# A change to a kernel

A Trainium2 kernel in raw Bass. Each change is traced through the code before it is run; then its result is given, and at the end why.

## The inputs

From the reference program:

~~~python
D_MODEL = 1024
BATCH = 1
SEQ = 512
DEPTH = 1
DEC_BATCH = 1
DEC_SEQ = 32
PAST_LEN = 256
CHUNK = 64
Q_BLOCK = 128
HG_HEADS = 4
HG_KDIM = 128
HG_VDIM = 128
HG_WIDTH = HG_HEADS * HG_KDIM
FOX_HEADS = 8
FOX_HEAD_DIM = 64
FOX_WIDTH = FOX_HEADS * FOX_HEAD_DIM
MIX_WIDTH = HG_WIDTH + FOX_WIDTH
IN_SPLITS = [HG_WIDTH, 2 * HG_WIDTH, 3 * HG_WIDTH, 4 * HG_WIDTH,
             4 * HG_WIDTH + FOX_WIDTH, 4 * HG_WIDTH + 2 * FOX_WIDTH, 4 * HG_WIDTH + 3 * FOX_WIDTH]
IN_COLS = 4 * HG_WIDTH + 3 * FOX_WIDTH + FOX_HEADS
N_EXPERTS = 16
N_GROUPS = 4
EXPERTS_PER_GROUP = N_EXPERTS // N_GROUPS
TOP_K = 2
D_EXPERT = 512
N_MOD = 6
FOX_F_BIAS_INIT = 3.0
EPS = 1e-6
kernel_name = 'hybrid_hgrn2_fox_moe_stream_step'
_drawn_inputs = setup_inputs
def setup_inputs(seed: int = 0) -> dict:
    key = jax.random.key(seed)
    ks = jax.random.split(key, 24)
    f32 = jnp.float32
    def nrm(k, shape, scale=1.0):
        return jax.random.normal(k, shape, f32) * scale
    d_in = D_MODEL ** -0.5
    return {
        'x_prompt': nrm(ks[0], (BATCH, SEQ, D_MODEL)),
        'x_sample': nrm(ks[1], (DEC_BATCH, DEC_SEQ, D_MODEL)),
        'cache_fox_k': nrm(ks[2], (DEPTH, DEC_BATCH, PAST_LEN, FOX_HEADS, FOX_HEAD_DIM)),
        'cache_fox_v': nrm(ks[3], (DEPTH, DEC_BATCH, PAST_LEN, FOX_HEADS, FOX_HEAD_DIM)),
        'cache_fox_logf': jax.nn.log_sigmoid(FOX_F_BIAS_INIT + nrm(ks[4], (DEPTH, DEC_BATCH, PAST_LEN, FOX_HEADS))),
        'state_hgrn': nrm(ks[5], (DEPTH, DEC_BATCH, HG_HEADS, HG_KDIM, HG_VDIM), 0.5),
        'c_prompt': nrm(ks[6], (BATCH, D_MODEL)),
        'c_sample': nrm(ks[7], (DEC_BATCH, D_MODEL)),
        'norm_mix_gain': 1.0 + nrm(ks[8], (DEPTH, D_MODEL), 0.02),
        'norm_ffn_gain': 1.0 + nrm(ks[9], (DEPTH, D_MODEL), 0.02),
        'w_ada': nrm(ks[10], (DEPTH, D_MODEL, N_MOD * D_MODEL), 0.5 * d_in),
        'b_ada': nrm(ks[11], (DEPTH, N_MOD * D_MODEL), 0.02),
        'w_in': nrm(ks[12], (DEPTH, D_MODEL, IN_COLS), d_in),
        'hg_lower_bounds': nrm(ks[13], (DEPTH, HG_WIDTH), 0.1),
        'hg_norm_gain': 1.0 + nrm(ks[14], (DEPTH, HG_WIDTH), 0.02),
        'fox_f_bias': FOX_F_BIAS_INIT + nrm(ks[15], (DEPTH, FOX_HEADS), 0.1),
        'fox_out_gain': 1.0 + nrm(ks[16], (DEPTH, FOX_WIDTH), 0.02),
        'w_out': nrm(ks[17], (DEPTH, MIX_WIDTH, D_MODEL), MIX_WIDTH ** -0.5),
        'w_router': nrm(ks[18], (D_MODEL, N_EXPERTS), d_in),
        'b_router': nrm(ks[19], (N_EXPERTS,), 0.01),
        'w_exp_gate': nrm(ks[20], (DEPTH, N_EXPERTS, D_MODEL, D_EXPERT), d_in),
        'w_exp_up': nrm(ks[21], (DEPTH, N_EXPERTS, D_MODEL, D_EXPERT), d_in),
        'w_exp_down': nrm(ks[22], (DEPTH, N_EXPERTS, D_EXPERT, D_MODEL), D_EXPERT ** -0.5),
        'final_norm_gain': 1.0 + nrm(ks[23], (D_MODEL,), 0.02),
    }
def setup_inputs(seed=0):
    import zlib
    import numpy as np
    out = dict(_drawn_inputs(seed))
    spreads = {}
    factors = {'state_hgrn': 8.0,
     'hg_norm_gain': 28.959,
     'fox_out_gain': 16.862,
     'final_norm_gain': 8.467,
     'norm_ffn_gain': 4.035}
    for name, (base, spread) in spreads.items():
        noise = np.random.default_rng([zlib.crc32(name.encode()), seed]).standard_normal(out[name].shape)
        drawn = base * np.exp(spread * noise) if base else spread * noise
        out[name] = jnp.asarray(drawn.astype(out[name].dtype))
    for name, factor in factors.items():
        out[name] = (out[name] * factor).astype(out[name].dtype)
    return out
~~~

## The kernel

This version passes the check below. Parts that the changes do not touch are left out, as marked.

~~~python
from contextlib import ExitStack
import concourse.bass as bass
from concourse import mybir
F32 = mybir.dt.float32
I32 = mybir.dt.int32
ALU = mybir.AluOpType
ACT = mybir.ActivationFunctionType
AX = mybir.AxisListType
P = 128
D = 1024
KT = D // P
SEQ, NDEC, PAST = 512, 32, 256
TOK = SEQ + NDEC
HALF = TOK // 2
NTILE = 5
ROWS = [P] * 4 + [NDEC]
HGH, HW = 4, 512
FH, FD = 8, 64
# ... lines 19 to 27 stand in the diff
NEG = -1e30
def wide(ap):
    return ap.unsqueeze(2).broadcast_to([P, NTILE, NE])
def levels(n):
    return [i for i, half in enumerate(LEVELS) if 2 * half <= n]
def bcast(ap, parts):
    return ap.partition_broadcast(parts)
def build(nc, a, out):
    ctx = ExitStack()
    with ctx:
        def sb(name, shape, dt=F32):
            return ctx.enter_context(nc.sbuf_tensor(name, shape, dt))
        def sem(name):
            return ctx.enter_context(nc.semaphore(name))
        W = sb("weights", [P, 12 * SLOT])
        x = sb("x", [P, NTILE, D])
        hT = sb("hT", [P, KT, TOK])
        R = sb("R", [P, 18560])
        ident = sb("ident", [P, P])
        cpad = sb("cpad", [P, KT, 32])
        st = sb("stats", [P, 160])
        bank = [ctx.enter_context(nc.psum_tensor(f"bank{i}", [P, 512], F32)) for i in range(8)]
        def view(t, off, *shape):
            n = 1
            for s in shape:
                n *= s
            v = t[:, off:off + n]
            if len(shape) == 2:
                v = v.rearrange("p (a b) -> p a b", b=shape[1])
            if len(shape) == 3:
                v = v.rearrange("p (a b c) -> p a b c", b=shape[1], c=shape[2])
            return v
# ... lines 60 to 84 left out
        ip, it, ix = (view(W, WA + 6144 + 32 * n, 32).bitcast(I32) for n in range(3))
# ... lines 86 to 125 left out
        h2_d = dram("h2_d", (TOK, D))
        y_d = dram("y_d", (2 * TOK, D))
# ... lines 128 to 158 left out
        for step, after in reversed(list(zip(range(-1, NTILE), (1, 4, 6, 8, 10, 11)))):
# ... lines 160 to 210 left out
        rank, before, last = {}, {}, {}
# ... lines 212 to 219 left out
        def taken(eng, name):
            who, n = rank[name]
            eng.wait_ge(read_out[who], n)
        order = {"act": [], "dve": []}
        def read(eng, name, ins):
            assert rank[name] == (eng, len(order[eng]) + 1), name
            order[eng].append(name)
            ins.then_inc(read_out[eng], 1)
# ... lines 228 to 282 left out
        s_rd = sem("routing_ready")
# ... lines 284 to 287 left out
        def vlink(dve, ins):
            steps["dve"] += 1
            ins.then_inc(s_dv, 1)
            dve.wait_ge(s_dv, steps["dve"])
# ... lines 292 to 317 left out
        for r, first in enumerate(("hT00", "hf00", "fk0")):
            for k in range(KT):
                lastuse[f"ada{r}_{k}"] = first if k < (2 if r == 0 else 4) else f"ada{r}"
# ... lines 321 to 330 left out
            eng.wait_ge(s_w[s], value)
        def wslot(name, width):
            s, _, n, _ = loads[name]
# ... lines 334 to 360 stand in the diff
        msk6 = view(R, 5904, NTILE + 1, NE)
        msk = msk6[:, 0:NTILE, :]
        cmps = [view(R, 320 * n, NTILE * NG, EPG, EPG) for n in range(2)]
        before4 = view(R, T0 + 160, EPG, EPG)
        gts = view(R, T0 + 240, NTILE, NE)
        t80 = [view(R, T0 + 320 + 80 * n, NTILE, NE) for n in range(6)]
        g20 = [view(R, T0 + 800 + 20 * n, NTILE, NG) for n in range(8)]
        brt = view(R, T0 + 960, NE)
        s5 = [view(R, T0 + 992 + 8 * n, NTILE) for n in range(6)]
        gA, gB = view(R, T0 + 912, NTILE), view(R, T0 + 920, NTILE)
        tri = view(R, T0 + 1072, P)
        ones = view(R, T0 + 1200, P)
# ... lines 373 to 393 stand in the diff
        fing = view(hflat, 2 * D, D)
        jk = view(hflat, 3 * D, D)
        s_ya = [sem(f"y_rows_in{i}") for i in range(NTILE)]
        s_ph3 = sem("final_in")
        s_ga = sem("higher_output_gated")
        s_gated = sem("combined_and_gated")
        s_comb = sem("residual_added")
# ... lines 401 to 413 stand in the diff
            dst = wexp(par)[piece // 2]
            src = (wg, wu, wd)[piece // 2][:, bass.ds(e, 1), :, :].rearrange("p o k f -> p (o k) f")
            ks = dst.shape[1] // 2
            ks = slice((piece % 2) * ks, (piece % 2 + 1) * ks)
            sp.dma_start(dst[:, ks, :], src[:, ks, :]).then_inc(s_we[par][place % 2], 16)
# ... lines 419 to 423 left out
        def _(sp):
# ... lines 425 to 429 left out
            for name, _, _ in ring:
# ... lines 431 to 441 left out
                elif name.startswith("wo"):
                    k = int(name[2])
                    sp.dma_start(wslot(name, D), w_out[:, 2 * k:2 * k + 2, :]).then_inc(s_w[s], 16)
# ... lines 445 to 447 left out
            def first_pieces(e, places, pieces):
                for place, piece in zip(places, pieces):
                    load_piece(sp, e, place, e, piece, recent.pop(0))
                    recent.append((s_we[e][place % 2], 16 * (place // 2 + 1)))
# ... lines 452 to 458 left out
            sp.wait_ge(s_x2, 2 * NTILE)
            first_pieces(1, (2, 3), (2, 3))
# ... lines 461 to 467 stand in the diff
                sp.dma_start(gateF[0:n, gi, :], bcast(mod_d[gi, 5 * D:6 * D], n)).then_inc(s_ph3, 16)
            sp.dma_start(fing, bcast(a["final_norm_gain"], P)).then_inc(s_ph3, 16)
            sp.wait_ge(s_rd, 1)
            def next_expert(par, e, uses):
# ... lines 472 to 481 stand in the diff
                    else:
                        before = (s_we[par][piece % 2], uses * 48 + 16 * (piece // 2))
                    load_piece(sp, par, piece, e, piece, before)
            with sp.Fori(1, NE // 3) as three:
# ... lines 486 to 494 stand in the diff
                sp.dma_start(yb[i][0:n, :], y_d[TOK + i * P:TOK + i * P + n, :]).then_inc(s_ya[i], 16)
            for i in range(NTILE):
# ... lines 497 to 508 left out
        def _(pool):
# ... lines 510 to 512 left out
            plink(pool, g.memset(ident[:], 0.0))
            g.affine_select(ident[:], ident[:], [[-1, P]], ALU.not_equal, 1.0, base=0,
                            channel_multiplier=1).then_inc(s_ident, 1)
            g.memset(cpad[:], 0.0).then_inc(s_cpad, 1)
            g.iota(ip, [[0, 32]], base=0, channel_multiplier=1)
            g.iota(it, [[1, 32]], base=0, channel_multiplier=0).then_inc(s_iota, 1)
# ... lines 519 to 537 left out
            for h in range(HGH):
                taken(pool, f"hq{h}1")
                g.tensor_scalar(qs[:, h, :], qs[:, h, :], float(P) ** -0.5, None, ALU.mult).then_inc(s_qs, 1)
# ... lines 541 to 593 left out
            def mask_future(q):
                blk = ckB[:, :, q * P:(q + 1) * P] if q < 4 else ckS[0:NDEC, :, PAST:]
                g.affine_select(blk, blk, [[0, FH], [-1, ROWS[q]]], ALU.is_ge, NEG, base=0,
                                channel_multiplier=1).then_inc(s_mask, 1)
# ... lines 598 to 617 left out
            for gi in range(2):
                n = P if gi == 0 else NDEC
                pool.dma_start(mod1[0:n, gi, :], bcast(mod_d[gi, SLOT:2 * SLOT], n)).then_inc(s_mod1, 16)
                pool.dma_start(mod2[0:n, gi, :], bcast(mod_d[gi, 4 * D:5 * D], n)).then_inc(s_mod1, 16)
            pool.dma_start(ngain, bcast(a["norm_ffn_gain"][0], P)).then_inc(s_mod1, 16)
            for n, q in enumerate(QT[1:]):
# ... lines 624 to 629 left out
            plink(pool, g.memset(tri, 1.0))
            g.affine_select(tri, tri, [[1, P]], ALU.is_gt, 0.0, base=0, channel_multiplier=-1)
# ... lines 632 to 638 stand in the diff
                       allow_small_or_imprecise_dtypes=True)
                ins = g.iota(entry[:, c * NTILE:(c + 1) * NTILE, 1], [[P, NTILE]], base=(c - 8) * TOK, channel_multiplier=1,
                             allow_small_or_imprecise_dtypes=True)
            ins.then_inc(s_rc, 1)
            def residual(i):
                n = ROWS[i]
                pool.wait_ge(s_x[i], 32)
                for c in range(2):
                    taken(pool, f"y{i}{c if i < 4 else 0}")
                    xs = x[0:n, i, c * 512:(c + 1) * 512]
                    g.tensor_tensor(xs, xs, gt[c][0:n, :], ALU.add).then_inc(s_x2, 1)
            def shift_h2(i):
                n, gi = ROWS[i], i // 4
                pool.wait_ge(s_h2a, i + 1)
                g.tensor_tensor(h2[i][0:n, :], h2[i][0:n, :], mod1[0:n, gi, D:2 * D], ALU.add).then_inc(s_h2, 1)
                pool.wait_ge(s_h2, i + 1)
                pool.dma_start(h2_d[i * P:i * P + n, :], h2[i][0:n, :]).then_inc(s_h2w[i % 2], 16)
# ... lines 656 to 658 left out
                shift_h2(i - 1)
            shift_h2(3)
# ... lines 661 to 699 stand in the diff
                g.tensor_tensor(x[0:n, i, :], x[0:n, i, :], ya[i][0:n, :], ALU.add).then_inc(s_comb, 1)
        @block.scalar
        def _(act):
            A = nc.scalar
            filled(act, "cT")
            act.wait_ge(s_cpad, 1)
            A.copy(gainT, bank[0][:, 16:24])
            read("act", "cT", A.activation(cpad[:, :, 0:2].rearrange("p k g -> p g k"),
                                           bank[0][:, 0:16].rearrange("p (g k) -> p g k", g=2), ACT.Silu))
            act.wait_ge(s_ident, 1)
            for i in range(NTILE):
# ... lines 711 to 714 left out
                A.activation(h1[0][0:n, :], x[0:n, i, :], ACT.Square, accum_out=st[0:n, i:i + 1]).then_inc(s_ss, 1)
            for i in range(NTILE):
                n = ROWS[i]
                for c in range(2):
                    filled(act, f"hT{i}{c}")
                    read("act", f"hT{i}{c}", A.copy(hT[:, 4 * c:4 * c + 4, i * P:i * P + n],
# ... lines 721 to 742 left out
            for h in range(HGH):
# ... lines 744 to 746 left out
                A.activation(ex, ex, ACT.Ln, bias=1.0).then_inc(s_ln, 1)
                act.wait_ge(s_kx, h + 1)
                A.activation(kk[:, h, :], fr, ACT.Exp).then_inc(s_kk, 1)
# ... lines 750 to 763 left out
            def exp_levels(i):
                n = ROWS[i]
                for lv in levels(n):
                    seen["lv"] += 1
                    act.wait_ge(s_lv, seen["lv"])
                    A.activation(X[i % 2][:, lv, :, 0:n], X[i % 2][:, lv, :, 0:n], ACT.Exp).then_inc(s_le, 1)
            def exp_ends(i):
                n = ROWS[i]
                act.wait_ge(s_ke, i + 1)
                A.activation(E[i % 2][:, :, 0:n], bb[:, :, i * P:i * P + n], ACT.Exp).then_inc(s_le, 1)
                A.activation(kE[i % 2][:, :, 0:n], kE[i % 2][:, :, 0:n], ACT.Exp).then_inc(s_le, 1)
# ... lines 775 to 777 left out
            A.activation(ssel[0:8, 0:TOK], ssel[0:8, 0:TOK], ACT.Ln, bias=1.0).then_inc(s_ln, 1)
# ... lines 779 to 803 left out
            def fox_squares(n_q):
# ... lines 805 to 809 left out
                A.activation(osq[0:n, :], foxo[0:n, q, :], ACT.Square, accum_out=st[0:n, 80 + n_q:81 + n_q]).then_inc(s_fq, 1)
# ... lines 811 to 838 left out
            for i in range(NTILE):
# ... lines 840 to 843 left out
                read("act", f"m{i}0", A.copy(hT[:, 0:4, i * P:i * P + n],
                                             bank[(0, 2)[i % 2]][:, :].rearrange("p (k t) -> p k t", k=4)[:, :, 0:n]))
            def square_x2(i):
                n = ROWS[i]
                act.wait_ge(s_x2, 2 * i + 2)
                A.activation(h2[i][0:n, :], x[0:n, i, :], ACT.Square, accum_out=st[0:n, 90 + i:91 + i]).then_inc(s_x2q, 1)
            def h2_turned(i):
# ... lines 851 to 853 left out
                for c in range(2):
                    filled(act, f"r{i}{c}")
                    read("act", f"r{i}{c}", A.copy(h2T[i % 2][:, 4 * c:4 * c + 4, 0:n],
# ... lines 857 to 859 left out
            for i in range(NTILE):
                h2_turned(i)
                if i + 2 < NTILE:
# ... lines 863 to 893 stand in the diff
                A.activation(ya[i][0:n, :], ya[i][0:n, :], ACT.Copy, scale=gA[0:n, i:i + 1]).then_inc(s_ga, 1)
            gate_a(0)
            gate_a(1)
            gate_a(2)
            for i in range(NTILE):
# ... lines 899 to 904 left out
                A.activation(jk[0:n, :], x[0:n, i, :], ACT.Square, accum_out=st[0:n, 100 + i:101 + i]).then_inc(s_fsq, 1)
        def route(dve, V):
            vlink(dve, V.memset(prb, 0.0))
            filled(dve, "lg")
            lb = bank[2][:, 0:NTILE * NE].rearrange("p (n e) -> p n e", e=NE)
            vlink(dve, V.tensor_copy(prb[:, 0:4, :], lb[:, 0:4, :]))
            read("dve", "lg", V.tensor_copy(prb[0:NDEC, 4, :], lb[0:NDEC, 4, :]))
# ... lines 912 to 920 left out
            def ranks(values, rk):
                n = values.shape[1]
                greater, equal = (c[:, 0:n] for c in cmps)
                other, own = (values.unsqueeze(d).broadcast_to([P, n, EPG, EPG]) for d in (2, 3))
                V.tensor_tensor(greater, other, own, ALU.is_gt)
                vlink(dve, V.tensor_tensor(equal, other, own, ALU.is_equal))
                vlink(dve, V.tensor_tensor(equal, equal, before4.unsqueeze(1).broadcast_to([P, n, EPG, EPG]), ALU.mult))
                vlink(dve, V.tensor_tensor(greater, greater, equal, ALU.add))
                vlink(dve, V.tensor_reduce(rk, greater, AX.X, ALU.add))
# ... lines 930 to 935 left out
            vlink(dve, V.tensor_reduce(g20[1].rearrange("p n g -> p (n g)"), t80[1].rearrange(fours, j=EPG), AX.X, ALU.add))
            ranks(g20[1], g20[2])
            vlink(dve, V.tensor_scalar(g20[3], g20[2], 0.0, None, ALU.is_equal))
            vlink(dve, V.tensor_tensor(msk4, msk4, g20[3].rearrange("p n g -> p (n g)").unsqueeze(2).broadcast_to([P, NTILE * NG, EPG]), ALU.mult))
            vlink(dve, V.memset(msk[32:64, 4, :], 0.0))
            V.memset(msk[64:128, 4, :], 0.0).then_inc(s_mk, 1)
            dve.wait_ge(s_mk, 1)
# ... lines 943 to 949 stand in the diff
            pb = bank[3][:, 0:NTILE * NE].rearrange("p (n e) -> p n e", e=NE)
            read("dve", "pos", V.tensor_tensor(t80[2], pb, tf[3].unsqueeze(1).broadcast_to([P, NTILE, NE]), ALU.add))
            taken(dve, "pos")
            vlink(dve, V.tensor_tensor(t80[2], t80[2], msk, ALU.mult))
            V.tensor_reduce(s5[4], t80[2], AX.X, ALU.max)
            vlink(dve, V.tensor_reduce(s5[5], t80[2], AX.X, ALU.add))
# ... lines 956 to 966 stand in the diff
                            entry.unsqueeze(2).broadcast_to([P, 2 * NTILE, MAXT + 2, 2]), ALU.mult).then_inc(s_oh, 1)
# ... lines 968 to 977 stand in the diff
            vlink(dve, V.tensor_reduce(s5[3], gts, AX.X, ALU.add))
            V.memset(s5[3][32:64, 4:5], 1.0)
# ... lines 980 to 982 left out
            vlink(dve, V.tensor_tensor(t80[3], t80[2], wide(s5[4]), ALU.is_equal))
            vlink(dve, V.tensor_tensor(t80[3], t80[3], gts, ALU.mult))
            V.tensor_reduce(gA, t80[3], AX.X, ALU.add)
            vlink(dve, V.tensor_tensor(t80[4], gts, t80[3], ALU.subtract))
            vlink(dve, V.tensor_reduce(gB, t80[4], AX.X, ALU.add))
        @block.vector
        def _(dve):
            V = nc.vector
            def rstd(y, ss, width):
                n, w = y.shape[0], y.shape[1]
                v, t = st[0:n, 110:110 + w], st[0:n, 118:118 + w]
                vlink(dve, V.tensor_scalar(v, ss, 1.0 / width, EPS, ALU.mult, ALU.add))
                yi = y.bitcast(I32)
                vlink(dve, V.tensor_scalar(yi, v.bitcast(I32), 1, None, ALU.logical_shift_right))
                vlink(dve, V.tensor_scalar(yi, yi, -1.0, float(0x5f3759df), ALU.mult, ALU.add))
# ... lines 998 to 1080 left out
            def end_exponents(i):
                n = ROWS[i]
                bt = bb[:, :, i * P:i * P + n]
                V.tensor_tensor(kE[i % 2][:, :, 0:n], bt[:, :, n - 1:n].broadcast_to([P, HGH, n]), bt, ALU.subtract).then_inc(s_ke, 1)
# ... lines 1085 to 1109 left out
            V.scalar_tensor_tensor(lf[0:8, SEQ + PAST:], cf[0:8, SEQ:TOK], 0.0, ssel[0:8, SEQ:TOK], ALU.min, ALU.subtract).then_inc(s_lf, 1)
# ... lines 1111 to 1113 left out
            V.tensor_scalar(cf[0:8, :], cf[0:8, :], -float(FD) ** 0.5, None, ALU.mult).then_inc(s_cf, 1)
# ... lines 1115 to 1234 left out
            for i in range(4):
                for c in range(2):
# ... lines 1237 to 1239 left out
                    read("dve", f"y{i}{c}", V.tensor_tensor(gt[c], bank[4 + (2 * i + c) % 4][:, :],
# ... lines 1241 to 1248 left out
            read("dve", "y40", ins)
            dve.wait_ge(s_x[4], 32)
            taken(dve, "y40")
            for c in range(2):
                xs = x[0:NDEC, 4, c * 512:(c + 1) * 512]
                V.tensor_tensor(xs, xs, gt[c][0:NDEC, :], ALU.add).then_inc(s_x2, 1)
            scale_h2(3)
            scale_h2(4)
# ... lines 1257 to 1295 stand in the diff
                A_, B_ = ya[i][0:n, :], yb[i][0:n, :]
                dve.wait_ge(s_ga, i + 1)
                vlink(dve, V.scalar_tensor_tensor(A_, B_, gB[0:n, i:i + 1], A_, ALU.mult, ALU.add))
                V.tensor_tensor(A_, A_, gateF[0:n, gi, :], ALU.mult).then_inc(s_gated, 1)
            def roots(first, stop):
                dve.wait_ge(s_fsq, stop)
                rstd(st[:, 105 + first:105 + stop], st[:, 100 + first:100 + stop], D)
# ... lines 1303 to 1315 left out
        def fox_values(pe, T, n_q, q, h, end=None):
# ... lines 1317 to 1329 left out
        def _(pe):
            T = nc.tensor
# ... lines 1332 to 1426 left out
            def attention(i):
# ... lines 1428 to 1439 left out
                for c, nm in enumerate(("Da", "Db")):
# ... lines 1441 to 1443 left out
                    for hh in range(2):
                        h = 2 * c + hh
                        for lv in range(2, 8):
                            for j in range(n // 32):
                                b = slice(32 * j, 32 * j + 32)
                                tb = slice(t0 + 32 * j, t0 + 32 * j + 32)
# ... lines 1450 to 1499 left out
            for n_q, q in enumerate(QT):
# ... lines 1501 to 1506 left out
                for h in range(FH + 1):
# ... lines 1508 to 1521 left out
                    if h:
# ... lines 1523 to 1526 left out
                        tb = chunk(bank[2 + h % 2])
# ... lines 1528 to 1575 left out
            for k in range(KT):
                for j in range(4):
                    ins = T.matmul(bank[4][32 * j:32 * j + 32, 0:256], hT[:, k, SEQ:], wslot(f"wo{k // 2}", D)[:, k % 2, j * 256:(j + 1) * 256],
                                   start=(k == 0), stop=(k == KT - 1))
# ... lines 1580 to 1588 left out
            ends = (NTILE + 1) * NE
            T.matmul(bank[3][:, 0:ends], tri, flat, start=True, stop=False)
            for j in range(1, NTILE + 1):
                ins = T.matmul(bank[3][:, j * NE:ends], ones, flat[:, 0:ends - j * NE], start=False, stop=(j == NTILE))
            end("pos", ins)
# ... lines 1594 to 1651 stand in the diff
_OUTS = [('y_prompt', (1, 512, 1024)), ('y_sample', (1, 32, 1024)), ('hgrn_state_prompt', (1, 1, 4, 128, 128)),
         ('fox_k_prompt', (1, 1, 512, 8, 64)), ('fox_v_prompt', (1, 1, 512, 8, 64)), ('fox_logf_prompt', (1, 1, 512, 8)),
# ... lines 1654 to 1673 left out
~~~

## The check

Each version is built for the chip and then run in the instruction-level simulator with its race detector on. The run must end, and the outputs must be finite and agree with the reference within bounds. A version can fail by a data race, a semaphore race, a deadlock, NaN or inf, wrong values, a read of memory that it has not written, or a refusal by the build. The simulator fills memory that was never written with NaN and refuses most reads of bytes that still belong to an earlier tile.

## Change 1, to the kernel above

~~~diff
--- before.py
+++ after.py
@@ -19,9 +19,10 @@
 NE, NG, EPG = 16, 4, 4
 DE = 512
 FT = DE // P
-ET = 64
+ET = 32
 CAPT = (TOK + ET - 1) // ET
-MAXT = NE + 2 * TOK // ET
+MAXT = 2 * NE + 2 * TOK // ET
+QD = D // 4
 EPS = 1e-6
 SLOT = 2048
 LEVELS = [64, 32, 16, 8, 4, 2, 1]
@@ -334,27 +335,25 @@
             return view(W, s * SLOT, n * SLOT // width, width)
         s_we = [[sem(f"expert_buffer{n}_{c}_in") for c in ("even", "odd")] for n in range(3)]
         s_released = sem("memory_released")
-        s_gath = sem("rows_gathered")
+        s_gath = [sem(f"rows_gathered{n}") for n in range(2)]
         s_idx = sem("index_copied")
-        s_xp = sem("rows_transposed")
-        s_xta = sem("xT_low_ready")
-        s_xtb = sem("xT_high_ready")
-        s_gu = sem("gate_up_half_done")
+        s_begun = sem("row_moves_begun")
+        s_xs = sem("rows_reordered")
+        s_xt = sem("xT_ready")
+        s_gu = sem("gate_up_done")
         s_sil = sem("silu_done")
         s_he = sem("hidden_ready")
-        s_begun = sem("transposes_begun")
-        s_ht = sem("hidden_transposed")
-        s_hc = sem("hiddenT_ready")
+        s_ht = sem("hiddenT_ready")
         s_yd = sem("down_done")
-        s_yea = sem("y_low_read")
-        s_yeb = sem("y_high_read")
-        s_yst = sem("y_stored")
-        xg = view(R, 0, D)
-        XT = view(R, D, KT, ET)
-        heT = view(R, D + 512, FT, ET)
-        hs = view(R, 2 * D, DE)
-        he = view(R, 2 * D + 512, DE)
-        ysb = view(R, 3 * D, D)
+        s_ye = sem("y_evicted")
+        s_yst = [sem(f"y_stored{n}") for n in range(2)]
+        xg = view(R, 0, 2 * QD)
+        xsort = view(R, 512, KT, ET)
+        XT = view(R, 768, KT, ET)
+        hs = view(R, 1024, P)
+        he = view(R, 1152, FT, ET)
+        heT = view(R, 1280, FT, ET)
+        ysb = view(R, 1408, 2 * QD)
         T0 = 4 * D
         prb = view(R, T0, NTILE, NE)
         sel = view(R, T0 + 80, NTILE, NE)
@@ -373,21 +372,24 @@
         tf = [view(R, T0 + 1328 + 16 * n, NE) for n in range(4)]
         cnt_i = view(R, T0 + 1392, NE).bitcast(I32)
         ntile_i = view(R, T0 + 1408, NE).bitcast(I32)
-        base_i = view(R, T0 + 1424, NE + 1).bitcast(I32)
-        idx1 = view(R, T0 + 1441, 1).bitcast(I32)
-        idx2 = view(R, T0 + 1442, 1).bitcast(I32)
+        base_i = view(R, T0 + 1424, NE + 3).bitcast(I32)
+        gather_rows = [view(R, T0 + 1210 + n, 1).bitcast(I32) for n in range(2)]
+        scatter_rows = [view(R, T0 + 1212 + n, 1).bitcast(I32) for n in range(2)]
+        quarter_i = view(R, T0 + 1214, 1).bitcast(I32)
+        quarter = view(R, T0 + 1443, 1)
+        quarter_out = view(R, T0 + 1215, 1)
         dst = view(R, T0 + 1444, 2 * NTILE)
         dst_i = view(R, T0 + 1454, 2 * NTILE).bitcast(I32)
         tile_i = view(R, T0 + 1072 - 32, 2 * NTILE).bitcast(I32)
         dst_r = view(R, T0 + 976, 2 * NTILE)
         dst_t = view(R, T0 + 1056, 2 * NTILE)
         entry = view(R, T0 + 1464, 2 * NTILE, 2)
-        iota_r = view(R, T0 + 1484, ET)
-        iota_t = view(R, T0 + 1548, MAXT + 2)
-        tseq = view(R, T0 + 1584, MAXT + 2, 2).bitcast(I32)
-        row_hot = view(R, 640, 2 * NTILE, ET)
-        tile_hot = view(R, 1280, 2 * NTILE, MAXT + 2)
-        tile_entry = view(R, 1664, 2 * NTILE, MAXT + 2, 2)
+        iota_r = view(R, T0 + 1484, P)
+        iota_t = view(R, T0 + 1484 + P, MAXT + 2)
+        tseq = view(R, T0 + 1072, MAXT + 2, 2).bitcast(I32)
+        row_hot = view(R, 640, 2 * NTILE, P)
+        tile_hot = view(R, 1920, 2 * NTILE, MAXT + 2)
+        tile_entry = view(R, 2600, 2 * NTILE, MAXT + 2, 2)
         ya = [view(W, 6 * SLOT + n * D, D) for n in range(NTILE)]
         yb = [view(W, 6 * SLOT + (NTILE + n) * D, D) for n in range(NTILE)]
         gateF = view(hflat, 0, 2, D)
@@ -401,13 +403,16 @@
         s_fsq = sem("final_square")
         s_fin = sem("final_ready")
         s_out = [sem(f"y_out{i}") for i in range(2)]
-        wg = a["w_exp_gate"].rearrange("l e (k p) f -> p (l e) k f", p=P)
-        wu = a["w_exp_up"].rearrange("l e (k p) f -> p (l e) k f", p=P)
-        wd = a["w_exp_down"].rearrange("l e (k p) f -> p (l e) k f", p=P)
+        wg = a["w_exp_gate"].rearrange("l e (p k) f -> p (l e) k f", p=P)
+        wu = a["w_exp_up"].rearrange("l e (p k) f -> p (l e) k f", p=P)
+        wd = a["w_exp_down"].rearrange("l e (p k) f -> p (l e) k f", p=P)
         wmem = [(W, 0), (W, 6 * SLOT), (R, 18560 - 6 * SLOT)]
         def wexp(par):
             t, b = wmem[par]
             return (view(t, b, KT, DE), view(t, b + 2 * SLOT, KT, DE), view(t, b + 4 * SLOT, FT, D))
+        def wpair(par):
+            t, b = wmem[par]
+            return view(t, b, 2, KT, DE)
         def load_piece(sp, par, place, e, piece, two_before):
             if two_before:
                 sp.wait_ge(*two_before)
@@ -461,7 +466,7 @@
             filled(sp, "lg")
             first_pieces(1, (4, 5), (4, 5))
             both(sp, s_h2w)
-            sp.wait_ge(s_gath, 16)
+            sp.wait_ge(s_gath[0], 16)
             first_pieces(2, range(3, 6), (0, 1, 2))
             for gi in range(2):
                 n = P if gi == 0 else NDEC
@@ -472,10 +477,10 @@
                 done = sp.value_load(base_i[0:1, bass.ds(e - 2, 1)], min_val=1, max_val=MAXT)
                 for piece in range(6):
                     if piece == 0:
-                        sp.wait_ge(s_gu, done * 2)
+                        sp.wait_ge(s_gu, done)
                         sp.sem_inc(s_released, 1)
                     if piece == 4:
-                        sp.wait_ge(s_yd, done)
+                        sp.wait_ge(s_yd, done + 1)
                         sp.sem_inc(s_released, 1)
                     if piece < 2:
                         before = (s_we[par - 1][piece], uses * 48 + 48 if par else uses * 48)
@@ -486,9 +491,10 @@
                 for par in range(3):
                     next_expert(par, three * 3 + par, three)
             next_expert(0, NE - 1, NE // 3)
-            total = sp.value_load(base_i[0:1, NE:NE + 1], min_val=NE, max_val=MAXT)
-            sp.wait_ge(s_yd, total)
-            sp.wait_ge(s_yst, total * 16 + 16)
+            pairs = sp.value_load(base_i[0:1, NE + 1:NE + 2], min_val=NE, max_val=MAXT // 2)
+            for n in range(2):
+                sp.wait_ge(s_yst[n], pairs * 16)
+                sp.sem_inc(s_released, 1)
             def load_y(i):
                 n = ROWS[i]
                 sp.dma_start(ya[i][0:n, :], y_d[i * P:i * P + n, :]).then_inc(s_ya[i], 16)
@@ -632,7 +638,8 @@
             g.memset(msk6[:, NTILE, :], 0.0)
             plink(pool, g.memset(before4, 1.0))
             g.affine_select(before4, before4, [[1, EPG], [-1, EPG]], ALU.is_gt, 0.0, base=0, channel_multiplier=0)
-            g.iota(iota_r, [[1, ET]], base=0, channel_multiplier=0, allow_small_or_imprecise_dtypes=True)
+            g.iota(iota_r, [[0, P // ET], [1, ET]], base=0, channel_multiplier=0, allow_small_or_imprecise_dtypes=True)
+            g.iota(quarter_i, [[0, 1]], base=0, channel_multiplier=1)
             g.iota(iota_t, [[1, MAXT + 2]], base=0, channel_multiplier=0, allow_small_or_imprecise_dtypes=True)
             for c in range(2):
                 g.iota(entry[:, c * NTILE:(c + 1) * NTILE, 0], [[P, NTILE]], base=0, channel_multiplier=1,
@@ -661,39 +668,59 @@
             pool.wait_ge(s_h2s, 1)
             pool.dma_start(h2_d[SEQ:TOK, :], h2[4][0:NDEC, :]).then_inc(s_h2w[0], 16)
             pool.wait_ge(s_rd, 1)
-            total = pool.value_load(base_i[0:1, NE:NE + 1], min_val=NE, max_val=MAXT)
+            later_pairs = pool.value_load(base_i[0:1, NE + 2:NE + 3], min_val=NE - 1, max_val=MAXT // 2 - 1)
             both(pool, s_h2w)
-            pool.dma_start(ysb[0:1, :], h2_d[0:1, :]).then_inc(s_yst, 16)
-            last_token, last_y = pool.to_reg(TOK - 1), pool.to_reg(2 * TOK - 1)
-            gathers, scatters = pool.alloc_register("gathers"), pool.alloc_register("scatters")
-            pool.reg_mov(gathers, 0)
-            pool.reg_mov(scatters, 1)
-            def gather():
-                pool.reg_add(gathers, gathers, 1)
-                pool.indirect_dma_start(xg[0:ET], None, h2_d, bass.IndirectOffsetOnAxis(ap=idx1[0:ET], axis=0),
-                                        bounds_check=last_token, oob_is_err=False).then_inc(s_gath, 16)
-            g.tensor_copy(idx1[0:ET], tseq[0:ET, 0, 0:1]).then_inc(s_idx, 1)
-            pool.wait_ge(s_idx, 1)
-            gather()
-            pool.wait_ge(s_xp, 1)
-            g.tensor_copy(idx1[0:ET], tseq[0:ET, 1, 0:1]).then_inc(s_idx, 1)
-            pool.wait_ge(s_idx, 2)
-            gather()
-            with pool.Fori(0, total) as t:
-                pool.wait_ge(s_xp, t + 2)
-                g.tensor_copy(idx1[0:ET], tseq[0:ET, bass.ds(t + 2, 1), 0]).then_inc(s_idx, 1)
-                pool.wait_ge(s_idx, t * 2 + 3)
-                gather()
-                pool.wait_ge(s_yst, t * 16 + 16)
-                g.tensor_copy(idx2[0:ET], tseq[0:ET, bass.ds(t, 1), 1]).then_inc(s_idx, 1)
-                pool.wait_ge(s_idx, t * 2 + 4)
-                pool.wait_ge(s_yea, t + 2)
-                pool.wait_ge(s_yeb, t + 2)
-                pool.reg_add(scatters, scatters, 1)
-                pool.indirect_dma_start(y_d, bass.IndirectOffsetOnAxis(ap=idx2[0:ET], axis=0), ysb[0:ET], None,
-                                        bounds_check=last_y, oob_is_err=False).then_inc(s_yst, 16)
-            pool.wait_ge(s_gath, pool.snap(gathers, min_val=1, max_val=MAXT + 2) * 16)
-            pool.wait_ge(s_yst, pool.snap(scatters, min_val=1, max_val=MAXT + 1) * 16)
+            last_quarter, last_y = pool.to_reg(4 * TOK - 1), pool.to_reg(8 * TOK - 1)
+            h2_quarters = h2_d.rearrange("t (g d) -> (t g) d", g=4)
+            y_quarters = y_d.rearrange("t (g d) -> (t g) d", g=4)
+            def gather(par):
+                pool.sem_inc(s_begun, 1)
+                pool.indirect_dma_start(xg[:, par * QD:(par + 1) * QD], None, h2_quarters,
+                                        bass.IndirectOffsetOnAxis(ap=gather_rows[par], axis=0),
+                                        bounds_check=last_quarter, oob_is_err=False).then_inc(s_gath[par], 16)
+            def scatter(par):
+                pool.sem_inc(s_begun, 1)
+                pool.indirect_dma_start(y_quarters, bass.IndirectOffsetOnAxis(ap=scatter_rows[par], axis=0),
+                                        ysb[:, par * QD:(par + 1) * QD], None,
+                                        bounds_check=last_y, oob_is_err=False).then_inc(s_yst[par], 16)
+            for n in range(2):
+                g.tensor_copy(gather_rows[n], tseq[:, n, 0:1]).then_inc(s_idx, 1)
+                pool.wait_ge(s_idx, n + 1)
+                gather(n)
+            def next_gather(u, par):
+                pool.wait_ge(s_xs, u * 2 + (par + 1))
+                g.tensor_copy(gather_rows[par], tseq[:, bass.ds(u * 2 + (par + 2), 1), 0]).then_inc(s_idx, 1)
+            def next_scatter(u, par):
+                if not isinstance(u, int):
+                    pool.wait_ge(s_yst[par], u * 16)
+                g.tensor_copy(scatter_rows[par], tseq[:, bass.ds(u * 2 + par, 1), 1]).then_inc(s_idx, 1)
+                pool.wait_ge(s_ye, u * 2 + (par + 2))
+            for par in range(2):
+                next_gather(0, par)
+                pool.wait_ge(s_idx, par + 3)
+                gather(par)
+            for par in range(2):
+                next_gather(1, par)
+                pool.wait_ge(s_idx, 2 * par + 5)
+                gather(par)
+                next_scatter(0, par)
+                pool.wait_ge(s_idx, 2 * par + 6)
+                scatter(par)
+            with pool.Fori(1, later_pairs) as u:
+                for par in range(2):
+                    next_gather(u + 1, par)
+                    pool.wait_ge(s_idx, u * 4 + (2 * par + 5))
+                    gather(par)
+                    next_scatter(u, par)
+                    pool.wait_ge(s_idx, u * 4 + (2 * par + 6))
+                    scatter(par)
+            for par in range(2):
+                next_scatter(later_pairs, par)
+                pool.wait_ge(s_idx, later_pairs * 4 + (par + 5))
+                scatter(par)
+            for n in range(2):
+                pool.wait_ge(s_gath[n], later_pairs * 16 + 32)
+                pool.wait_ge(s_yst[n], later_pairs * 16 + 16)
             for i in range(NTILE):
                 n = ROWS[i]
                 pool.wait_ge(s_gated, i + 1)
@@ -863,31 +890,31 @@
                     square_x2(i + 2)
             act.wait_ge(s_lx, 1)
             A.activation(prb, prb, ACT.Exp).then_inc(s_lex, 1)
-            def xt_low():
-                A.copy(XT[:, 0:4, :], bank[0][:, 0:4 * ET].rearrange("p (k t) -> p k t", k=4)).then_inc(s_xta, 1)
             act.wait_ge(s_rd, 1)
-            act.sem_inc(s_yea, 1)
-            total = act.value_load(base_i[0:1, NE:NE + 1], min_val=NE, max_val=MAXT)
-            act.wait_ge(s_xp, 1)
-            xt_low()
-            def silu(t, c):
-                act.wait_ge(s_gu, t * 2 + (c + 1))
-                A.activation(hs[ET:2 * ET, c * 256:(c + 1) * 256], bank[2 + c][0:ET, 0:256], ACT.Silu).then_inc(s_sil, 1)
-            def y_low(t):
-                act.wait_ge(s_yd, t)
-                act.wait_ge(s_yst, t * 16)
-                A.copy(ysb[0:ET, 0:512], bank[6][0:ET, :]).then_inc(s_yea, 1)
-            silu(0, 0)
-            silu(0, 1)
-            act.wait_ge(s_xp, 2)
-            xt_low()
-            with act.Fori(1, total) as t:
-                silu(t, 0)
-                y_low(t)
-                silu(t, 1)
-                act.wait_ge(s_xp, t + 2)
-                xt_low()
-            y_low(total)
+            act.sem_inc(s_ye, 1)
+            total = act.value_load(base_i[0:1, NE:NE + 1], min_val=2 * NE, max_val=MAXT)
+            later_pairs = act.value_load(base_i[0:1, NE + 2:NE + 3], min_val=NE - 1, max_val=MAXT // 2 - 1)
+            def silu(t):
+                act.wait_ge(s_gu, t + 1)
+                A.activation(hs, bank[2][:, 0:P], ACT.Silu).then_inc(s_sil, 1)
+            def y_out(n, place):
+                act.wait_ge(s_yd, n + 1)
+                A.copy(ysb[:, bass.ds(place * QD, QD)], bank[6][:, 0:QD]).then_inc(s_ye, 1)
+            silu(0)
+            for t in range(1, 5):
+                silu(t)
+                if t > 2:
+                    act.wait_ge(s_yst[(t + 1) % 2], 16)
+                y_out(t, (t + 1) % 2)
+            with act.Fori(5, total) as t:
+                silu(t)
+                act.wait_ge(s_yst[0], (t - 1) // 2 * 16)
+                act.wait_ge(s_yst[1], (t - 2) // 2 * 16)
+                y_out(t, (t + 1) % 2)
+            for n in range(2):
+                act.wait_ge(s_yst[n], later_pairs * 16)
+            y_out(total, (total + 1) % 2)
+            act.sem_inc(s_ye, 1)
             def gate_a(i):
                 n = ROWS[i]
                 act.wait_ge(s_ya[i], 32)
@@ -943,7 +970,7 @@
             filled(dve, "pos")
             vlink(dve, V.tensor_scalar(cnt_i, bank[3][:, NTILE * NE:(NTILE + 1) * NE], float(ET - 1), None, ALU.add))
             vlink(dve, V.tensor_scalar(cnt_i, cnt_i, -ET, None, ALU.bitwise_and))
-            vlink(dve, V.tensor_scalar(tf[1], cnt_i, 1.0 / ET, 1.0, ALU.mult, ALU.max))
+            vlink(dve, V.tensor_scalar(tf[1], cnt_i, 1.0 / ET, 2.0, ALU.mult, ALU.max))
             vlink(dve, V.tensor_tensor_scan(tf[2], tf[1], tf[1], 0.0, ALU.add, ALU.bypass))
             vlink(dve, V.tensor_tensor(tf[3], tf[2], tf[1], ALU.subtract))
             vlink(dve, V.tensor_scalar(tf[3], tf[3], float(ET), 1.0, ALU.mult, ALU.add))
@@ -956,11 +983,14 @@
             V.tensor_scalar(dst[:, 0:NTILE], s5[4], -1.0, None, ALU.add)
             vlink(dve, V.scalar_tensor_tensor(dst[:, NTILE:], s5[5], -1.0, s5[4], ALU.add, ALU.subtract))
             vlink(dve, V.tensor_copy(dst_i, dst))
-            vlink(dve, V.tensor_scalar(tile_i, dst_i, 6, None, ALU.arith_shift_right))
+            V.tensor_scalar(quarter_i, quarter_i, 5, None, ALU.arith_shift_right)
+            vlink(dve, V.tensor_scalar(tile_i, dst_i, 5, None, ALU.arith_shift_right))
+            V.tensor_copy(quarter, quarter_i)
             vlink(dve, V.tensor_copy(dst_t, tile_i))
             vlink(dve, V.scalar_tensor_tensor(dst_r, dst_t, -float(ET), dst, ALU.mult, ALU.add))
-            V.tensor_tensor(row_hot, iota_r.unsqueeze(1).broadcast_to([P, 2 * NTILE, ET]),
-                            dst_r.unsqueeze(2).broadcast_to([P, 2 * NTILE, ET]), ALU.is_equal)
+            V.tensor_scalar(quarter_out, quarter, float(32 * TOK), None, ALU.add)
+            V.tensor_tensor(row_hot, iota_r.unsqueeze(1).broadcast_to([P, 2 * NTILE, P]),
+                            dst_r.unsqueeze(2).broadcast_to([P, 2 * NTILE, P]), ALU.is_equal)
             vlink(dve, V.tensor_tensor(tile_hot, iota_t.unsqueeze(1).broadcast_to([P, 2 * NTILE, MAXT + 2]),
                                        dst_t.unsqueeze(2).broadcast_to([P, 2 * NTILE, MAXT + 2]), ALU.is_equal))
             V.tensor_tensor(tile_entry, tile_hot.unsqueeze(3).broadcast_to([P, 2 * NTILE, MAXT + 2, 2]),
@@ -968,10 +998,13 @@
             V.tensor_copy(ntile_i[0:1, :], tf[1][0:1, :])
             V.memset(base_i[0:1, 0:1], 0)
             vlink(dve, V.tensor_copy(base_i[0:1, 1:NE + 1], tf[2][0:1, :]))
+            vlink(dve, V.tensor_scalar(base_i[0:1, NE + 1:NE + 2], tf[2][0:1, NE - 1:NE], 1.0, None, ALU.add))
+            vlink(dve, V.tensor_scalar(base_i[0:1, NE + 1:NE + 2], base_i[0:1, NE + 1:NE + 2], 1, None, ALU.arith_shift_right))
+            vlink(dve, V.tensor_scalar(base_i[0:1, NE + 2:NE + 3], base_i[0:1, NE + 1:NE + 2], -1.0, None, ALU.add))
             filled(dve, "tab")
-            tb = bank[5][0:ET, 0:2 * (MAXT + 2)].rearrange("p (t c) -> p t c", c=2)
-            V.tensor_copy(tseq[0:ET, :, 0], tb[:, :, 0])
-            read("dve", "tab", V.tensor_scalar(tseq[0:ET, :, 1], tb[:, :, 1], float(8 * TOK), None, ALU.add))
+            tb = bank[5][:, 0:2 * (MAXT + 2)].rearrange("p (t c) -> p t c", c=2)
+            V.tensor_scalar(tseq[:, :, 0], tb[:, :, 0], 4.0, quarter, ALU.mult, ALU.add)
+            read("dve", "tab", V.tensor_scalar(tseq[:, :, 1], tb[:, :, 1], 4.0, quarter_out, ALU.mult, ALU.add))
             taken(dve, "tab")
             dve.sem_inc(s_rd, 1)
             vlink(dve, V.tensor_tensor(gts, prb, msk, ALU.mult))
@@ -1257,39 +1290,32 @@
             dve.wait_ge(s_h2a, NTILE)
             V.tensor_tensor(h2[4][0:NDEC, :], h2[4][0:NDEC, :], mod1[0:NDEC, 1, D:2 * D], ALU.add).then_inc(s_h2s, 1)
             route(dve, V)
-            def xt_high():
-                V.tensor_copy(XT[:, 4:8, :], bank[1][:, 0:4 * ET].rearrange("p (k t) -> p k t", k=4)).then_inc(s_xtb, 1)
-            def hidden(t, c):
-                dve.wait_ge(s_sil, t * 2 + (c + 1))
-                fs = slice(c * 256, (c + 1) * 256)
-                V.tensor_tensor(he[0:ET, fs], hs[ET:2 * ET, fs], bank[2 + c][ET:2 * ET, 0:256], ALU.mult).then_inc(s_he, 1)
-            def hidden_t(t, c):
-                dve.wait_ge(s_ht, t * 2 + (c + 1))
-                V.tensor_copy(heT[:, 2 * c:2 * c + 2, :], bank[4 + c][:, 0:2 * ET].rearrange("p (f t) -> p f t", f=2)).then_inc(s_hc, 1)
             dve.wait_ge(s_rd, 1)
-            dve.sem_inc(s_yeb, 1)
-            total = dve.value_load(base_i[0:1, NE:NE + 1], min_val=NE, max_val=MAXT)
-            dve.wait_ge(s_xp, 1)
-            xt_high()
-            def y_high(t):
-                dve.wait_ge(s_yd, t)
-                dve.wait_ge(s_yst, t * 16)
-                V.tensor_copy(ysb[0:ET, 512:1024], bank[6][ET:2 * ET, :]).then_inc(s_yeb, 1)
-            hidden(0, 0)
-            hidden(0, 1)
-            hidden_t(0, 0)
-            dve.wait_ge(s_xp, 2)
-            xt_high()
-            hidden_t(0, 1)
-            with dve.Fori(1, total) as t:
-                hidden(t, 0)
-                y_high(t)
-                hidden(t, 1)
-                hidden_t(t, 0)
-                dve.wait_ge(s_xp, t + 2)
-                xt_high()
-                hidden_t(t, 1)
-            y_high(total)
+            dve.sem_inc(s_he, 1)
+            total = dve.value_load(base_i[0:1, NE:NE + 1], min_val=2 * NE, max_val=MAXT)
+            def reorder_rows(t, place):
+                dve.wait_ge(s_gath[0], t // 2 * 16 + 16)
+                if not isinstance(t, int) or t:
+                    dve.wait_ge(s_gath[1], (t + 1) // 2 * 16)
+                V.tensor_copy(xsort, xg[:, bass.ds(place * QD, QD)].rearrange("p (r b) -> p b r", b=KT)).then_inc(s_xs, 1)
+                dve.wait_ge(s_xs, t + 1)
+            def turn_rows(t):
+                V.transpose(XT.rearrange("p b r -> p (b r)"), xsort.rearrange("p b r -> p (b r)")).then_inc(s_xt, 1)
+                dve.wait_ge(s_xt, t + 1)
+            reorder_rows(0, 0)
+            turn_rows(0)
+            reorder_rows(1, 1)
+            with dve.Fori(0, total) as t:
+                dve.wait_ge(s_gu, t + 1)
+                turn_rows(t + 1)
+                dve.wait_ge(s_sil, t + 1)
+                V.tensor_tensor(he.rearrange("p b r -> p r b"), hs.rearrange("p (r b) -> p r b", b=FT),
+                                bank[2][:, P:2 * P].rearrange("p (r b) -> p r b", b=FT), ALU.mult).then_inc(s_he, 1)
+                reorder_rows(t + 2, t % 2)
+                dve.wait_ge(s_he, t + 2)
+                dve.wait_ge(s_yd, t + 1)
+                V.transpose(heT.rearrange("p b r -> p (b r)"), he.rearrange("p b r -> p (b r)")).then_inc(s_ht, 1)
+                dve.wait_ge(s_ht, t + 1)
             dve.wait_ge(s_ph3, 48)
             def combine(i):
                 n, gi = ROWS[i], i // 4
@@ -1594,58 +1620,49 @@
             begin("tab")
             pe.wait_ge(s_oh, 1)
             for j in range(2 * NTILE):
-                ins = T.matmul(bank[5][0:ET, 0:2 * (MAXT + 2)], row_hot[:, j, :], tile_entry[:, j, :, :].rearrange("p t c -> p (t c)"),
+                ins = T.matmul(bank[5][:, 0:2 * (MAXT + 2)], row_hot[:, j, :], tile_entry[:, j, :, :].rearrange("p t c -> p (t c)"),
                                start=(j == 0), stop=(j == 2 * NTILE - 1))
             end("tab", ins)
-            def transpose_rows():
+            pe.wait_ge(s_rd, 1)
+            taken(pe, "tab")
+            pe.sem_inc(s_yd, 1)
+            def gate_up(par, t):
+                W2 = wpair(par)
+                pe.wait_ge(s_xt, t + 1)
+                pe.wait_ge(s_he, t + 1)
                 for k in range(KT):
-                    ins = T.transpose(bank[k // 4][:, (k % 4) * ET:(k % 4 + 1) * ET], xg[0:ET, k * P:(k + 1) * P], ident[0:ET, 0:ET])
-                ins.then_inc(s_xp, 1)
-            def transpose_hidden(t, c):
-                pe.wait_ge(s_he, t * 2 + (c + 1))
-                pe.sem_inc(s_begun, 1)
-                for f in range(2):
-                    ins = T.transpose(bank[4 + c][:, f * ET:(f + 1) * ET], he[0:ET, (2 * c + f) * P:(2 * c + f + 1) * P],
-                                      ident[0:ET, 0:ET])
-                ins.then_inc(s_ht, 1)
-            taken(pe, "tab")
-            pe.wait_ge(s_rd, 1)
-            pe.wait_ge(s_gath, 16)
-            transpose_rows()
-            def expert(par, e, loads_done):
-                Wg, Wu, Wd = wexp(par)
+                    for j in range(4):
+                        ins = T.matmul(bank[2][32 * j:32 * j + 32, 0:2 * P].rearrange("p (w f) -> p w f", w=2), XT[:, k, :],
+                                       W2[:, :, k, j * P:(j + 1) * P], start=(k == 0), stop=(k == KT - 1))
+                ins.then_inc(s_gu, 1)
+            def down(par, n):
+                Wd = wexp(par)[2]
+                pe.wait_ge(s_ht, n)
+                pe.wait_ge(s_ye, n)
+                for f in range(FT):
+                    for j in range(4):
+                        ins = T.matmul(bank[6][32 * j:32 * j + 32, 0:QD], heT[:, f, :], Wd[:, f, j * QD:(j + 1) * QD],
+                                       start=(f == 0), stop=(f == FT - 1))
+                ins.then_inc(s_yd, 1)
+            def expert(par, e, loads_done, first=False):
                 for c in range(2):
                     pe.wait_ge(s_we[par][c], loads_done)
-                nt = pe.value_load(ntile_i[0:1, bass.ds(e, 1)], min_val=1, max_val=CAPT)
+                nt = pe.value_load(ntile_i[0:1, bass.ds(e, 1)], min_val=2, max_val=CAPT)
                 base = pe.value_load(base_i[0:1, bass.ds(e, 1)], min_val=0, max_val=MAXT)
-                with pe.Fori(0, nt) as i:
-                    t = base + i
-                    pe.wait_ge(s_xta, t + 1)
-                    pe.wait_ge(s_xtb, t + 1)
-                    for c in range(2):
-                        for k in range(KT):
-                            for half, w in enumerate((Wg, Wu)):
-                                ins = T.matmul(bank[2 + c][ET * half:ET * half + ET, 0:256], XT[:, k, :],
-                                               w[:, k, c * 256:(c + 1) * 256], start=(k == 0), stop=(k == KT - 1))
-                        ins.then_inc(s_gu, 1)
-                    transpose_hidden(t, 0)
-                    pe.wait_ge(s_gath, t * 16 + 32)
-                    pe.sem_inc(s_begun, 1)
-                    transpose_rows()
-                    transpose_hidden(t, 1)
-                    pe.wait_ge(s_yea, t + 1)
-                    pe.wait_ge(s_yeb, t + 1)
-                    for f in range(FT):
-                        if f % 2 == 0:
-                            pe.wait_ge(s_hc, t * 2 + (f // 2 + 1))
-                        for half in range(2):
-                            ins = T.matmul(bank[6][ET * half:ET * half + ET, :], heT[:, f, :],
-                                           Wd[:, f, half * 512:(half + 1) * 512], start=(f == 0), stop=(f == FT - 1))
-                    ins.then_inc(s_yd, 1)
-            with pe.Fori(0, NE // 3) as three:
+                gate_up(par, base)
+                if not first:
+                    down((par + 2) % 3, base)
+                with pe.Fori(1, nt) as i:
+                    gate_up(par, base + i)
+                    down(par, base + i)
+            for par in range(3):
+                expert(par, par, 48, first=(par == 0))
+            with pe.Fori(1, NE // 3) as three:
                 for par in range(3):
                     expert(par, three * 3 + par, three * 48 + 48)
             expert(0, NE - 1, (NE // 3 + 1) * 48)
+            total = pe.value_load(base_i[0:1, NE:NE + 1], min_val=2 * NE, max_val=MAXT)
+            down(0, total)
 _INS = ['x_prompt', 'x_sample', 'cache_fox_k', 'cache_fox_v', 'cache_fox_logf', 'state_hgrn', 'c_prompt', 'c_sample',
         'norm_mix_gain', 'norm_ffn_gain', 'w_ada', 'b_ada', 'w_in', 'hg_lower_bounds', 'hg_norm_gain', 'fox_f_bias',
         'fox_out_gain', 'w_out', 'w_router', 'b_router', 'w_exp_gate', 'w_exp_up', 'w_exp_down', 'final_norm_gain']
~~~

### Trace

1. Hunks in order.
   - Constants: `ET` 64→32, `MAXT` 33→66 (2·16 + 1088/32), `QD` = 256.
   - Semaphores and views: per-parity `s_gath` and `s_yst`; new `xg`, `xsort`, `XT`, `hs`, `he`, `heT`, `ysb` in R.
   - Index views: `base_i` grows to 19. `gather_rows`, `scatter_rows`, `quarter_i`, `quarter_out` sit at T0+1210..1215, `tseq` at T0+1072. `row_hot`, `tile_hot`, `tile_entry` grow.
   - Expert weights: layout `(p k)`, and `wpair`.
   - SP: waits on `s_gu`, `s_yd`, `s_yst`.
   - Pool setup: `iota_r` repeats four times; new iota into `quarter_i`.
   - Pool loop: quarter-row gathers and scatters, two parities.
   - ACT: `silu`, `y_out` on banks 2 and 6.
   - DVE routing: minimum 2 tiles, shift 5, `quarter`, pair counts, table scaled by 4.
   - DVE loop: reorder, 32×32 transpose, gated product.
   - PE: four 32-column tiles in banks 2 and 6, `down` one tile behind.

2. Spans, with T0 = 4096. `tseq` has 68·2 = 136 words, T0+1072..1208, on `tri` (1072..1200) and the start of `ones`. `iota_r` is 1484..1612 and `iota_t` 1612..1680, ending at word 5776, below `msk6` at 5904. `base_i` is 1424..1443, `quarter` 1443, `dst` 1444: no overlap. `row_hot` 640..1920, `tile_hot` 1920..2600 and `tile_entry` 2600..3960 stay below T0. Whether an earlier h2-era buffer still uses words up to 3960 lies in lines left out.

3. Does `tseq` on `tri` clobber a live operand? `tri` and `ones` are read by the "pos" matmuls, and `tseq` is written after `filled(dve, "tab")`, which follows "pos". That closes. `gather_rows` and `scatter_rows` (1210..1213) are written by Pool after `pool.wait_ge(s_rd, 1)`, and `quarter_out` (1215) by DVE after `filled(dve, "pos")`. Those close too.

4. Is `quarter_i` equally late? `ones = view(R, T0 + 1200, P)` is unchanged and covers 1200..1328. `quarter_i = view(R, T0 + 1214, 1)` is therefore column 14 of `ones`. Its writer is `g.iota(quarter_i, [[0, 1]], base=0, channel_multiplier=1)`, in Pool's setup before `ins.then_inc(s_rc, 1)` and before `residual`. The "pos" matmuls need the mask, which needs the router logits, which need h2, which needs the residual that Pool adds later for tiles 0 to 3. So the iota lands before "pos" on every schedule.

5. Could the fill of `ones` come after the iota and repair it? The fill line is left out. If it were later, `quarter_i` would hold the bits of 1.0 when DVE runs `V.tensor_scalar(quarter_i, quarter_i, 5, None, ALU.arith_shift_right)` after "pos", and every quarter index would be ruined. If it is earlier, column 14 of `ones` holds integers 0..127, which as fp32 are subnormals, effectively zero. The same 128 words must be 1.0 at the matmul and p just after it, and no printed line writes them between. The conflict stands either way; printed Pool lines from `tri` to `s_rc` contain no fill, so the earlier fill is the likely case.

6. Effect on "pos". `T.matmul(bank[3][:, j * NE:ends], ones, flat[...])` uses `ones` as lhsT, and the Trainium skill's TensorE page gives the product as lhsT.T @ rhs, so column 14 produces output partition 14. That partition receives only its `tri` term: for tiles 1 to 4 the counts of earlier tiles are missing. Its total-count block is tri against the zeroed `msk6[:, NTILE, :]`, plus nothing, so 0.

7. On partition 14, `cnt_i` = 0, `tf[1]` = max(0, 2) = 2 for every expert, and `tf[3]` = 64·e + 1. Tokens 14, 142, 270, 398 and 526 get `dst` = 64·e plus a within-tile rank instead of their real slot. `base_i` and `ntile_i` come from partition 0 and stay right, so loop trip counts are unaffected and no hang follows.

8. What do ten misplaced entries do? 1088 real entries fill most of the padded slots, so most of the ten fall on an occupied slot. The table matmul adds contributions: two tokens in one slot give `tseq[:, :, 0]` = 4·(t1+t2)+quarter, and column 1 holds two offsets of (c−8)·544 against one +32·TOK, about −4·8·544 plus small terms, which is negative. Neither token's row number is produced. Where a misplaced entry lands in free padding, another expert's weights are applied and the value is finite but wrong.

9. Consequence in `y_d`: the scatter writes only rows that the table names. A collided pair leaves both rows of `y_d` never written, while `load_y` reads every row. Unwritten memory is NaN in the simulator, and `load_y` would read it. How the indirect DMA treats the negative index the Trainium skill does not say; with `oob_is_err=False` a skip is expected.

10. Tile loop, DVE/PE/ACT. `s_he`, `s_ye` and `s_yd` each start at 1. `gate_up(t)` waits `s_he` ≥ t+1, so product t−1 has read bank 2 and `hs`. `turn_rows(t+1)` waits `s_gu` ≥ t+1, protecting `XT`. The `heT` write at t waits `s_yd` ≥ t+1, so down(t), which reads tile t−1, is finished. At t=0 the seed passes. At the last trip, `down(0, total)` waits `s_ht` = total, which is reached. No cycle or race here.

11. Pool counts. Odd total 2p−1: ACT's extra `sem_inc(s_ye, 1)` gives 1+(2p−1)+1 = 2p+1, and the final scatter waits 2(p−1)+3 = 2p+1. Gathers per parity are p+1, matching `later_pairs * 16 + 32`. Scatters per parity are p, matching SP's `pairs * 16`. These close.

12. PE output tiles: partitions 32j with K=128 share a bank in separate quadrants, and the PSUM page makes the zero region per bank × quadrant, so each `start` clears only its own. The column-tiled groups close.

13. Ranking: the certain fault is `quarter_i` inside `ones`. It corrupts routing of partition 14. Collisions leave `y_d` rows unwritten, so NaN is the likelier first sign; finite wrong values come next, if collided rows somehow hold data, and an out-of-bounds report on the negative index after that. The forecast is a failure by NaN.

Verdict before the run: it produces NaN or inf (chance of passing: 6 in 100).

### Result

The version failed with a semaphore race.

~~~text
SemaphoreRace: Pool (I-846) waits for semaphore $193 y_evicted >= 45, which can be met by Activation (I-1463) (incremented it to 45) and also by Activation (I-1474) (incremented it to 46): on hardware the wait may pass after either.
~~~

## Trying a fix

Pool's last scatter waits for `s_ye` >= 2 * `later_pairs` + 3. Here that is 45, so there are 21 later pairs and 44 tiles. Activation seeds `s_ye` with 1; the copy in `y_out(total, ...)` brings it to 45 and the closing `act.sem_inc(s_ye, 1)` to 46. That increment, which the change added for an odd total, runs on the sequencer and does not wait for the copy: it can make 45 while the copy still writes `ysb`. A repair must order it after the copy's increment; a wait on Activation for `total + 1` does so for either parity. The other seeds by `sem_inc` precede their engine increments. Steps 4 to 7 name a second fault: `quarter_i` lies in `ones`. It moves to word 1443, where `quarter` is later converted in place.

~~~diff
--- before.py
+++ after.py
@@ -376,5 +376,5 @@
         gather_rows = [view(R, T0 + 1210 + n, 1).bitcast(I32) for n in range(2)]
         scatter_rows = [view(R, T0 + 1212 + n, 1).bitcast(I32) for n in range(2)]
-        quarter_i = view(R, T0 + 1214, 1).bitcast(I32)
+        quarter_i = view(R, T0 + 1443, 1).bitcast(I32)
         quarter = view(R, T0 + 1443, 1)
         quarter_out = view(R, T0 + 1215, 1)
@@ -915,4 +915,5 @@
                 act.wait_ge(s_yst[n], later_pairs * 16)
             y_out(total, (total + 1) % 2)
+            act.wait_ge(s_ye, total + 1)
             act.sem_inc(s_ye, 1)
             def gate_a(i):
~~~

With an even total the spare increment now follows every increment that Pool counted; with an odd total Pool counts it too. The new wait is always reached, since the seed and the copies make `total + 1`. Word 1443 lies between `base_i` and `dst`, and the one-column conversion in place reads before it writes. The remaining risk is an older buffer in a left-out line that still uses that word, or a value fault hidden by the race. A pass is likely. Chance of passing: 82 in 100.

The patched version passed the check.

The run confirms that the race is gone. The patched version was not run on a chip. The wait cures the fault: the closing increment now comes after the last copy's, and the change keeps its parts; Activation gives up only running that increment early. The move of `quarter_i` to word 1443 was not tested alone, so the pass does not prove that hunk, though the printed views show the overlap it removes.

## Why change 1 failed

The deciding rule is in the Trainium skill's PSUM page: the sequencer only waits for earlier instructions to be dispatched, so a bare increment written below the producer, with no wait for the producer and no drain between them, is no completion signal. Before the change `act.sem_inc(s_yea, 1)` stood only as a seed ahead of the copies, and no bare increment followed one. A chip could scatter stale rows from `ysb[:, 256:512]`, so the harm is real there, though not run.

The trace in hindsight. Step 11 ends with "These close.", which is false for `s_ye`, although its sum is true: "ACT's extra `sem_inc(s_ye, 1)` gives 1+(2p−1)+1 = 2p+1". It added final totals and assumed that the increment lands after the copy. It tried only an odd total. With total 2p the wait for 2p+1 can be met by the copy or the increment; with 2p−1 the par-0 wait for 2p has the same ambiguity. Step 10 never asked how the two adjacent lines are ordered.

The second fault, `quarter_i` at T0+1214 inside `ones` (T0+1200..1328), stands as an overlap in the printed views, and the patched version lacks it. Its predicted NaN was never seen: the run stopped at the race, and by step 9 the unwritten rows are read only after the scatters. Step 13's forecast of NaN was therefore wrong for this run, since the last scatter's wait comes before those reads.

To carry over. When more than one increment of a semaphore can supply the value that a wait needs, an increment that the wait did not count must be ordered after the wait or after the increments that it counted. A bare `sem_inc` written below an engine instruction is not ordered after that instruction's increment by its place in the code. Check each such wait at both parities of the loop count, and not only the final sum.
